# A change to a kernel

A Trainium2 kernel in Tile for eight cores. Each change is traced through the code before it is run; then its result is given, and at the end why.

## The inputs

From the reference program:

~~~python
D_MODEL = 1024
BATCH = 1
SEQ = 2048
DEPTH = 2
N_A_LAYERS = DEPTH // 2
N_B_LAYERS = DEPTH - N_A_LAYERS
LRU_WIDTH = D_MODEL * 3 // 2
LRU_BLOCKS = 16
LRU_BLOCK_W = LRU_WIDTH // LRU_BLOCKS
CONV_WIDTH = 4
LRU_C = 8.0
N_Q_HEADS = 16
N_KV_HEADS = 2
GROUP = N_Q_HEADS // N_KV_HEADS
HEAD_DIM = 64
ATT_WIDTH = N_Q_HEADS * HEAD_DIM
WINDOW = 128
BLOCK = 128
EPS = 1e-6
kernel_name = "yoco_rglru_swa_sink_alibi_trunk"
_drawn_inputs = setup_float32
def setup_float32(seed: int = 0) -> dict:
    key = jax.random.key(0)
    ks = jax.random.split(key, 20)
    nA, nB, R, D = N_A_LAYERS, N_B_LAYERS, LRU_WIDTH, D_MODEL
    f32 = jnp.float32
    nrm = lambda k, shape, s: jax.random.normal(k, shape, f32) * s
    x = jax.random.normal(ks[0], (BATCH, SEQ, D), f32)
    a_norm_g = 1.0 + nrm(ks[1], (nA, D), 0.02)
    a_w_in = nrm(ks[2], (nA, D, 2 * R), D ** -0.5)
    a_conv_w = nrm(ks[3], (nA, CONV_WIDTH, R), CONV_WIDTH ** -0.5)
    a_conv_b = nrm(ks[4], (nA, R), 0.01)
    a_gate_r_w = nrm(ks[5], (nA, LRU_BLOCKS, LRU_BLOCK_W, LRU_BLOCK_W), LRU_BLOCK_W ** -0.5)
    a_gate_r_b = nrm(ks[6], (nA, R), 0.01)
    a_gate_i_w = nrm(ks[7], (nA, LRU_BLOCKS, LRU_BLOCK_W, LRU_BLOCK_W), LRU_BLOCK_W ** -0.5)
    a_gate_i_b = nrm(ks[8], (nA, R), 0.01)
    a8 = jax.random.uniform(ks[9], (nA, R), f32, 0.9, 0.999)
    a0 = a8 ** (1.0 / LRU_C)
    a_lambda = jnp.log(a0) - jnp.log1p(-a0)
    a_w_out = nrm(ks[10], (nA, R, D), R ** -0.5)
    kv_norm_g = 1.0 + nrm(ks[11], (D,), 0.02)
    w_kv = nrm(ks[12], (D, 2 * N_KV_HEADS * HEAD_DIM), D ** -0.5)
    k_norm_g = 1.0 + nrm(ks[13], (HEAD_DIM,), 0.02)
    b_norm_g = 1.0 + nrm(ks[14], (nB, D), 0.02)
    b_w_in = nrm(ks[15], (nB, D, 2 * ATT_WIDTH), D ** -0.5)
    q_norm_g = 1.0 + nrm(ks[16], (nB, HEAD_DIM), 0.02)
    sinks = nrm(ks[17], (nB, N_Q_HEADS), 0.5)
    b_w_out = nrm(ks[18], (nB, ATT_WIDTH, D), ATT_WIDTH ** -0.5)
    return {"x": x, "a_norm_g": a_norm_g, "a_w_in": a_w_in, "a_conv_w": a_conv_w,
            "a_conv_b": a_conv_b, "a_gate_r_w": a_gate_r_w, "a_gate_r_b": a_gate_r_b,
            "a_gate_i_w": a_gate_i_w, "a_gate_i_b": a_gate_i_b, "a_lambda": a_lambda,
            "a_w_out": a_w_out, "kv_norm_g": kv_norm_g, "w_kv": w_kv, "k_norm_g": k_norm_g,
            "b_norm_g": b_norm_g, "b_w_in": b_w_in, "q_norm_g": q_norm_g, "sinks": sinks,
            "b_w_out": b_w_out}
def setup_float32(seed=0):
    import zlib
    import numpy as np
    out = dict(_drawn_inputs(seed))
    spreads = {}
    factors = {'a_norm_g': 5.232,
     'a_gate_r_b': 8.0,
     'a_gate_i_b': 8.0,
     'kv_norm_g': 8.0,
     'k_norm_g': 8.0,
     'b_norm_g': 8.0,
     'q_norm_g': 8.0,
     'sinks': 64.0}
    for name, (base, spread) in spreads.items():
        noise = np.random.default_rng([zlib.crc32(name.encode()), seed]).standard_normal(out[name].shape)
        drawn = base * np.exp(spread * noise) if base else spread * noise
        out[name] = __import__('jax').numpy.asarray(drawn.astype(out[name].dtype))
    for name, factor in factors.items():
        out[name] = (out[name] * factor).astype(out[name].dtype)
    return out
def setup_inputs():
    return {k: jnp.asarray(v).astype(jnp.bfloat16) for k, v in setup_float32(0).items()}
~~~

## The kernel

This version passes the check below.

~~~python
import numpy as np
import ml_dtypes
import concourse.bass as bass
import concourse.tile as tile
from concourse import mybir
from concourse.libnrt import (
    PhysicalAddress,
    get_dma_mask_from_physical,
    logical_to_physical_core_id,
)
from concourse.kernels.custom_comms.operand import DstId, remote_transfer
_N_CORES = 8
F32 = mybir.dt.float32
BF = mybir.dt.bfloat16
F16 = mybir.dt.float16
ACT = mybir.ActivationFunctionType
ALU = mybir.AluOpType
X = mybir.AxisListType.X
D = 1024
R = 1536
T = 256
SQ2 = float(np.sqrt(2.0))
EPS = 1e-6
NEG = -float(2.0**100)
GROUPS = [list(range(8))]
C_ID, C_B = 0, 128
C_W = 384
(RW_CONVW, RW_CONVB, RW_BR, RW_BI, RW_LAM, RW_GA, RW_GKV, RW_GB) = (
    0, 48, 60, 72, 84, 96, 104, 112)
RW_N = 104
def input_shard_spec():
    return {}
def _route(arm, dst_rank):
    rank = arm.logical % 8
    src, dst = (
        logical_to_physical_core_id(arm.logical - rank + r, arm.node_id_4, trn_type="TRN2")
        for r in (rank, dst_rank))
    return PhysicalAddress.from_phys(dst), get_dma_mask_from_physical(src, dst)
def _send(arm, dst_rank, sem, src, dst):
    pa, mask = _route(arm, dst_rank)
    return remote_transfer(dst_ids=[DstId(rid=pa.rid, pnc=pa.pnc)], dma_engine_mask=mask,
                           remote_sem=sem.sem, src=src, dst=dst)
def _engines(src_rank, dst_rank):
    src, dst = (logical_to_physical_core_id(r, 0, trn_type="TRN2") for r in (src_rank, dst_rank))
    return bin(get_dma_mask_from_physical(src, dst)).count("1")
def _const_table():
    t = np.zeros((128, C_W), np.float32)
    t[:, C_ID:C_ID + 128] = np.eye(128, dtype=np.float32)
    q = np.arange(128)[:, None] + 128
    k = np.arange(256)[None, :]
    dist = q - k
    t[:, C_B:C_B + 256] = np.where((dist >= 0) & (dist < 128), -dist, NEG)
    return t.astype(ml_dtypes.bfloat16)
def _flag_table():
    t = np.zeros((8, 128, 16), np.float32)
    for r in range(8):
        t[r, :, r] = 1.0
        t[r, :, 9] = 32.0 if r > 0 else 0.0
        t[r, :, 10] = 0.0 if r > 0 else NEG
    return t
def kernel(tc: tile.TileContext, ins: dict, outs: list) -> None:
    nc = tc.nc
    V, S, G, PE, SP = nc.vector, nc.scalar, nc.gpsimd, nc.tensor, nc.sync
    out = outs[0]
    const_d = nc.inline_tensor(_const_table(), name="const_tab")
    flag_d = nc.inline_tensor(_flag_table(), name="flag_tab")
    x = ins["x"][0]
    pid = SP.partition_id()
    MS0 = tc.manual_schedule(engines={mybir.EngineType.Pool, mybir.EngineType.DVE})
    MS0.__enter__()
    P1 = tc.sbuf_pool(name="persist", bufs=1)
    P1e = P1.__enter__()
    PS = tc.psum_pool(name="ps", bufs=1)
    PSe = PS.__enter__()
    def ps2(shape, dt=F32):
        return PSe.tile(shape, dt, tag="two", bufs=2, name="ps_two")
    def ps1(shape, dt=F32):
        return PSe.tile(shape, dt, tag="one", bufs=4, name="ps_one")
    PA = tc.sbuf_pool(name="pa", bufs=1)
    PAe = PA.__enter__()
    xt = P1e.tile([128, 2, D], BF, name="xt")
    xh = P1e.tile([3, D], BF, name="xh")
    rows = P1e.tile([128, 128], BF, name="rows")
    flags = P1e.tile([128, 16], F32, name="flags")
    cst = P1e.tile([128, C_W], BF, name="cst")
    gqk = P1e.tile([128, 2], BF, name="gqk")
    sinkb = P1e.tile([128, 16], BF, name="sinkb")
    w1 = [P1e.tile([128, 8, 384], BF, tag=f"W1{g}", bufs=1, name=f"w1_{g}") for g in range(4)]
    w2 = [P1e.tile([128, 8, 768], BF, tag=f"W2{g}", bufs=1, name=f"w2_{g}") for g in range(2)]
    wkv = P1e.tile([128, 8, 256], F16, name="wkv")
    wb = P1e.tile([128, 8, 2048], F16, name="wb")
    def load_rows(eng, at, ap, n):
        eng.dma_start(rows[at:at + n, :], ap)
    V.memset(rows[:], 0.0)
    rows2 = P1e.tile([16, 128], BF, name="rows2")
    S.dma_start(cst[:], const_d[:, :])
    load_rows(S, RW_GA, ins["a_norm_g"][0].rearrange("(t p) -> t p", p=128), 8)
    load_rows(S, RW_CONVW, ins["a_conv_w"][0].rearrange("k (t p) -> (k t) p", p=128), 48)
    load_rows(G, RW_CONVB, ins["a_conv_b"][0].rearrange("(t p) -> t p", p=128), 12)
    load_rows(G, RW_BR, ins["a_gate_r_b"][0].rearrange("(t p) -> t p", p=128), 12)
    load_rows(G, RW_BI, ins["a_gate_i_b"][0].rearrange("(t p) -> t p", p=128), 12)
    load_rows(G, RW_LAM, ins["a_lambda"][0].rearrange("(t p) -> t p", p=128), 12)
    prev = (pid + 7) % 8
    SP.dma_start(xt[:, 0, :], x[bass.ds(pid * 256, 128), :])
    SP.dma_start(xh[:], x[bass.ds(prev * 256 + 253, 3), :])
    SP.dma_start(xt[:, 1, :], x[bass.ds(pid * 256 + 128, 128), :])
    SP.dma_start(flags[:], flag_d[bass.ds(pid, 1), :, :].rearrange("o p f -> (o p) f"))
    KT_BASE = {0: 0, 1: 256, 2: 640}
    KT_OT0 = {0: 0, 1: 0, 2: 1}
    bd = {}
    pieces = [(0, 0, 96, 0, 0), (1, 0, 32, 0, 96), (1, 32, 64, 1, 0),
              (2, 0, 64, 1, 64), (2, 64, 32, 2, 0), (3, 0, 96, 2, 32)]
    for nm in "ri":
        bd[nm] = PAe.tile([128, 4, 896], BF, name=f"bd_{nm}")
        V.memset(bd[nm][:], 0.0)
    win = ins["a_w_in"][0].rearrange("(k p) c -> p k c", p=128)
    def load_w1(g):
        SP.dma_start(w1[g][:], win[:, :, g * 384:(g + 1) * 384])
    def load_w2(g):
        SP.dma_start(w2[g][:], win[:, :, R + g * 768:R + (g + 1) * 768])
    load_w2(0)
    load_w1(0)
    load_w1(1)
    for nm in "ri":
        wsrc = ins[f"a_gate_{nm}_w"][0].rearrange("(g b) i j -> i g b j", b=4)
        for (b, r0, n, kt, p0) in pieces:
            c0 = KT_BASE[kt] + 96 * b - 128 * KT_OT0[kt]
            SP.dma_start(bd[nm][p0:p0 + n, :, c0:c0 + 96], wsrc[r0:r0 + n, :, b, :])
    load_w1(2)
    load_w1(3)
    SP.dma_start(wkv[:].bitcast(BF), ins["w_kv"][:].rearrange("(k p) c -> p k c", p=128))
    SP.dma_start(rows2[0:8, :], ins["kv_norm_g"][:].rearrange("(t p) -> t p", p=128))
    SP.dma_start(rows2[8:16, :], ins["b_norm_g"][0].rearrange("(t p) -> t p", p=128))
    for hf in range(2):
        pr = slice(hf * 64, hf * 64 + 64)
        SP.dma_start(gqk[pr, 0:1], ins["q_norm_g"][0].unsqueeze(1))
        SP.dma_start(gqk[pr, 1:2], ins["k_norm_g"][:].unsqueeze(1))
    SP.dma_start(sinkb[:], ins["sinks"][0].partition_broadcast(128))
    wbs = ins["b_w_in"][0].rearrange("(k p) c -> p k c", p=128)
    wos = ins["a_w_out"][0].rearrange("(k p) c -> p k c", p=128)
    wobs = ins["b_w_out"][0].rearrange("(k p) c -> p k c", p=128)
    def load_wb(g):
        SP.dma_start(wb[:, 2 * g:2 * g + 2, :].bitcast(BF), wbs[:, 2 * g:2 * g + 2, :])
    for g in range(4):
        load_wb(g)
    load_w2(1)
    wo, wob = {}, {}
    def load_wo(g):
        wo[g] = P1e.tile([128, 3, D], BF, tag=f"W1{g}", bufs=1, name=f"wo_{g}")
        SP.dma_start(wo[g][:], wos[:, 3 * g:3 * g + 3, :])
    def load_wob(g):
        wob[g] = P1e.tile([128, 4, D], BF, tag=f"W2{g}", bufs=1, name=f"wob_{g}")
        SP.dma_start(wob[g][:], wobs[:, 4 * g:4 * g + 4, :])
    ident = cst[:, C_ID:C_ID + 128]
    id16 = P1e.tile([128, 128], F16, name="id16")
    V.tensor_copy(id16[:], ident)
    mhalf = P1e.tile([128, 8], F32, name="mhalf")
    V.memset(mhalf[:], -0.5)
    hT = PAe.tile([128, 8, 259], F16, name="hT")
    srcs = [(0, xt[:, 0, :], 128), (1, xt[:, 1, :], 128), (2, xh[:], 3)]
    sst, rst, xns = {}, {}, []
    def n_sq(i):
        t, src, n = srcs[i]
        sq = P1e.tile([128, D], BF, tag="sqscr", bufs=1, name="sqscr")
        sst[i] = P1e.tile([128, 1], F32, tag="ss", bufs=4, name="ss")
        V.scalar_tensor_tensor(sq[:n, :], src, 1.0, src, ALU.mult, ALU.mult,
                               accum_out=sst[i][:n, :])
        V.tensor_scalar(sst[i][:n, :], sst[i][:n, :], D * EPS, None, ALU.add)
        rst[i] = P1e.tile([128, 1], F32, tag="rs", bufs=4, name="rs")
        G.tensor_tensor(rst[i][:n, :], sst[i][:n, :], mhalf[:n, 0:1], ALU.pow)
    def n_xn(i):
        t, src, n = srcs[i]
        xn = P1e.tile([128, D], F16, tag="xn", bufs=2, name="xn")
        mul = flags[:3, 9:10] if t == 2 else 32.0
        V.tensor_scalar(xn[:n, :], src, rst[i][:n, 0:1], mul, ALU.mult, ALU.mult)
        xns.append((t, xn, n))
    n_sq(0)
    n_sq(1)
    n_xn(0)
    n_sq(2)
    n_xn(1)
    vec_ps = ps1([128, 128], BF)
    PE.transpose(vec_ps[:], rows[:], ident)
    vec = P1e.tile([128, RW_N], F32, name="vec")
    V.tensor_copy(vec[:], vec_ps[:, 0:RW_N])
    def row(base, i):
        return vec[:, base + i:base + i + 1]
    for i_ in range(3):
        if i_ == 2:
            n_xn(2)
        t, xn, n = xns[i_]
        off = 0 if t == 2 else 3 + t * 128
        m = 4 if t == 2 else 128
        tp = ps1([128, 8, m], F16)
        for k in range(8):
            PE.transpose(tp[:, k, 0:n], xn[:n, k * 128:(k + 1) * 128], id16[:n, :n])
        V.tensor_tensor(hT[:, :, off:off + n], tp[:, :, 0:n],
                        vec[:, RW_GA:RW_GA + 8].unsqueeze(2).to_broadcast([128, 8, n]),
                        ALU.mult)
    dg = PAe.tile([128, 12, 4, 128], F16, name="dg")
    def diag(g, eng):
        for ti in range(3 * g, 3 * g + 3):
            for k in range(4):
                if eng is S:
                    S.activation(dg[:, ti, k, :], ident, ACT.Copy, scale=row(RW_CONVW, 12 * k + ti))
                else:
                    eng.tensor_scalar(dg[:, ti, k, :], ident, row(RW_CONVW, 12 * k + ti), None,
                                      ALU.mult)
    sqb = P1e.tile([128, 1], F32, name="sqb")
    G.memset(sqb[:], 0.25)
    lam = vec[:, RW_LAM:RW_LAM + 12]
    sp_t = P1e.tile([128, 4, 12], F32, name="sp_t")
    V.tensor_scalar(sp_t[:, 0, :], lam, -1.0, 0.0, ALU.mult, ALU.max)
    V.scalar_tensor_tensor(sp_t[:, 1, :], lam, -1.0, lam, ALU.mult, ALU.min)
    S.activation(sp_t[:, 2, :], sp_t[:, 1, :], ACT.Exp)
    S.activation(sp_t[:, 3, :], sp_t[:, 2, :], ACT.Ln, bias=1.0)
    cc = P1e.tile([128, 12], F32, name="cc")
    ch = P1e.tile([128, 12], F32, name="ch")
    V.tensor_tensor(cc[:], sp_t[:, 0, :], sp_t[:, 3, :], ALU.add)
    V.tensor_scalar(ch[:], cc[:], -4.0, None, ALU.mult)
    V.tensor_scalar(cc[:], cc[:], -8.0, None, ALU.mult)
    hbr = P1e.tile([128, 24], F32, name="hbr")
    V.tensor_scalar(hbr[:], vec[:, RW_BR:RW_BR + 24], 0.5, None, ALU.mult)
    a_all = PAe.tile([128, 12, T], F32, name="a_all")
    b_all = PAe.tile([128, 12, T], F16, name="b_all")
    sg = PAe.tile([128, 12, T], F16, name="sg")
    sumtr = P1e.tile([128, 12], F32, name="sumtr")
    cx = [P1e.tile([128, 12], F32, name=f"cx{h}") for h in range(2)]
    cxt = [P1e.tile([12, 128], F32, name=f"cxt{h}") for h in range(2)]
    rx = [P1e.tile([12, 8, 128], F32, name=f"rx{h}") for h in range(2)]
    carry = P1e.tile([128, 12], F32, name="carry")
    id32 = P1e.tile([128, 128], F32, name="id32")
    G.tensor_copy(id32[:], ident)
    xcs = {}
    xbs = {}
    def a_proj(ti):
        g, j = ti // 3, ti % 3
        if j == 0:
            xbs[g] = PAe.tile([128, 3, 259], F16, tag="xb", bufs=2, name="xb")
            xcs[g] = PAe.tile([128, 3, T], F16, tag="xc", bufs=2, name="xc")
        pt = ps1([128, 259])
        for k in range(8):
            PE.matmul(pt[:], w1[g][:, k, j * 128:(j + 1) * 128], hT[:, k, :],
                      start=k == 0, stop=k == 7)
        V.tensor_copy(xbs[g][:, j, :], pt[:])
    def a_conv(ti):
        g, j = ti // 3, ti % 3
        pc = ps1([128, T])
        for k in range(4):
            PE.matmul(pc[:], dg[:, ti, k, :], xbs[g][:, j, k:k + T], start=k == 0, stop=k == 3)
        V.tensor_scalar(xcs[g][:, j, :], pc[:], row(RW_CONVB, ti), None, ALU.add)
    a2s, ixs, tis = {}, {}, {}
    def a_gate(g, ot):
        xc = xcs[g]
        if ot == 0:
            tis[g] = PAe.tile([128, 3, T], F16, tag="ti", bufs=2, name="ti_t")
        ti_t = tis[g]
        tile_i = 3 * g + ot
        pt = ps2([128, 2, 512])
        kts = [kt for kt in range(3) if KT_OT0[kt] <= ot <= (1 if kt == 0 else 2)]
        for gi, nm in enumerate(("r", "i")):
            for kt in kts:
                c0 = KT_BASE[kt] + (ot - KT_OT0[kt]) * 128
                PE.matmul(pt[:, gi, 0:T], bd[nm][:, g, c0:c0 + 128], xc[:, kt, :],
                          start=kt == kts[0], stop=kt == kts[-1])
        tr = PAe.tile([128, T], F32, tag="tr", bufs=3, name="tr")
        S.activation(tr[:], pt[:, 0, 0:T], ACT.Tanh, bias=hbr[:, tile_i:tile_i + 1], scale=0.5,
                     accum_out=sumtr[:, tile_i:tile_i + 1])
        S.activation(ti_t[:, ot, :], pt[:, 1, 0:T], ACT.Tanh,
                     bias=hbr[:, 12 + tile_i:13 + tile_i], scale=0.5)
        S.activation(a_all[:, tile_i, :], tr[:], ACT.Exp, bias=ch[:, tile_i:tile_i + 1],
                     scale=ch[:, tile_i:tile_i + 1])
    def a_ix(g):
        a2s[g] = PAe.tile([128, 3, T], F32, tag="a2", bufs=2, name="a2")
        G.tensor_tensor(a2s[g][:], a_all[:, 3 * g:3 * g + 3, :], a_all[:, 3 * g:3 * g + 3, :],
                        ALU.mult)
        ixs[g] = PAe.tile([128, 3, T], F16, tag="ix", bufs=2, name="ix")
        V.scalar_tensor_tensor(ixs[g][:], tis[g][:], 1.0, xcs[g][:], ALU.add, ALU.mult)
    def a_tot(hf):
        sl = slice(6 * hf, 6 * hf + 6)
        lt = P1e.tile([128, 6], F32, tag="lt", bufs=2, name="lt")
        V.scalar_tensor_tensor(lt[:], sumtr[:, sl], float(T), ch[:, sl], ALU.add, ALU.mult)
        S.activation(cx[hf][:, 0:6], lt[:], ACT.Exp)
    sqs = {}
    def a_sqrt(g):
        sqs[g] = PAe.tile([128, 3, T], F16, tag="s", bufs=2, name="s")
        S.activation(sqs[g][:], a2s[g][:], ACT.Sqrt, bias=sqb[:, 0:1], scale=-0.25)
    def a_b(g):
        s, ix = sqs[g], ixs[g]
        V.tensor_tensor(b_all[:, 3 * g:3 * g + 3, :], ix[:], s[:], ALU.mult)
        hf, j0 = g // 2, 6 + 3 * (g % 2)
        for j in range(3):
            sc = PAe.tile([128, T], F32, tag="sc", bufs=2, name="sc")
            V.tensor_tensor_scan(sc[:], a_all[:, 3 * g + j, :], b_all[:, 3 * g + j, :],
                                 0.0, ALU.mult, ALU.add)
            V.tensor_copy(cx[hf][:, j0 + j:j0 + j + 1], sc[:, T - 1:T])
    def exch_t(hf):
        tp = ps1([12, 128])
        PE.transpose(tp[:], cx[hf][:], id32[:])
        V.tensor_copy(cxt[hf][:], tp[:])
    def exchange(hf):
        with tc.collective(replica_groups=GROUPS, shared_outs=[rx[hf][:]], sems=1) as c:
            inc = c.remote_dma_broadcast_einops(rx[hf][:], cxt[hf][:],
                                                remote_sem=c.sems[0], repeat="R p f -> S p R f")
            c.wait_inc(c.sems[0], inc, acquire=[rx[hf][:]])
    d0 = P1e.tile([128, 6, 9], F32, name="d0")
    d1 = P1e.tile([128, 6, 9], F32, name="d1")
    G.memset(d0[:], 0.0)
    G.memset(d1[:], 0.0)
    def prefix(hf):
        rp = ps1([128, 8, 12])
        for r in range(8):
            PE.transpose(rp[:, r, :], rx[hf][:, r, :], id32[:12, :12])
        V.tensor_copy(d0[:, :, 1:9], rp[:, :, 0:6].rearrange("p r t -> p t r"))
        V.tensor_copy(d1[:, :, 1:9], rp[:, :, 6:12].rearrange("p r t -> p t r"))
        pc = P1e.tile([128, 6, 9], F32, tag="pc", bufs=2, name="pc")
        V.tensor_tensor_scan(pc[:].rearrange("p t r -> p (t r)"),
                             d0[:].rearrange("p t r -> p (t r)"),
                             d1[:].rearrange("p t r -> p (t r)"), 0.0, ALU.mult, ALU.add)
        V.tensor_tensor(pc[:], pc[:], flags[:, 0:9].unsqueeze(1).to_broadcast([128, 6, 9]),
                        ALU.mult)
        V.tensor_reduce(carry[:, 6 * hf:6 * hf + 6], pc[:], X, ALU.add)
    def a_gproj(pt, t0, n):
        for u in range(n):
            ti = t0 + u
            for k in range(8):
                PE.matmul(pt[:, u, :], w2[ti // 6][:, k, (ti % 6) * 128:(ti % 6 + 1) * 128],
                          hT[:, k, 3:259], start=k == 0, stop=k == 7)
    def silu(pt, t0, n):
        S.activation(sg[:, t0:t0 + n, :], pt[:], ACT.Silu)
    diag(2, G)
    diag(3, G)
    MS0.__exit__(None, None, None)
    diag(0, S)
    for u in range(3):
        gp = ps1([128, 2, T])
        a_gproj(gp, 2 * u, 2)
        silu(gp, 2 * u, 2)
    diag(1, S)
    v2_ps = ps1([128, 16], BF)
    PE.transpose(v2_ps[:], rows2[:], ident[:16, :16])
    vec2 = P1e.tile([128, 16], F32, name="vec2")
    V.tensor_copy(vec2[:], v2_ps[:])
    wkv_b, wb_b = wkv[:].bitcast(BF), wb[:].bitcast(BF)
    for k in range(8):
        G.tensor_scalar(wkv[:, k, :], wkv_b[:, k, :], vec2[:, k:k + 1], None, ALU.mult)
    sid = P1e.tile([128, 8, 128], BF, name="sid")
    for i in range(8):
        G.tensor_scalar(sid[:, i, :], ident, 2.0 ** -(i + 1), None, ALU.mult)
    gq2 = P1e.tile([128, 1], F32, name="gq2")
    gk = P1e.tile([128, 1], F32, name="gk")
    V.tensor_scalar(gq2[0:64, :], gqk[0:64, 0:1], 0.125 / SQ2, None, ALU.mult)
    V.tensor_scalar(gq2[64:128, :], gqk[64:128, 0:1], 0.125, None, ALU.mult)
    V.tensor_copy(gk[:], gqk[:, 1:2])
    negc = P1e.tile([128, 2, 2], F32, name="negc")
    V.memset(negc[:, :, 0:1], -SQ2)
    V.memset(negc[:, :, 1:2], -1.0)
    sink = P1e.tile([128, 16], F32, name="sink")
    V.tensor_copy(sink[:], sinkb[:])
    nsink = P1e.tile([128, 16], F32, name="nsink")
    V.tensor_scalar(nsink[:], sink[:], -1.0, None, ALU.mult)
    btab = P1e.tile([128, 2, 2, 256], BF, name="btab")
    for d in range(2):
        G.tensor_scalar(btab[:, 0, d, 0:128], cst[:, C_B:C_B + 128], flags[:, 10:11], None, ALU.add)
        G.tensor_copy(btab[:, 0, d, 128:256], cst[:, C_B + 128:C_B + 256])
        G.tensor_copy(btab[:, 1, d, :], cst[:, C_B:C_B + 256])
    def wbscale(k):
        V.tensor_scalar(wb[:, k, :], wb_b[:, k, :], vec2[:, 8 + k:9 + k], None, ALU.mult)
    for i in range(12):
        a_proj(i)
        if i >= 2:
            a_conv(i - 2)
        if i == 5:
            a_gate(0, 0)
            a_gate(0, 1)
        if i == 6:
            a_gate(0, 2)
            a_ix(0)
        if i == 8:
            a_gate(1, 0)
            a_gate(1, 1)
            wbscale(0)
        if i == 9:
            a_gate(1, 2)
            a_tot(0)
            a_sqrt(0)
            a_ix(1)
            wbscale(1)
        if i == 10:
            a_sqrt(1)
            a_b(0)
        if i == 11:
            a_gate(2, 0)
            a_b(1)
    for g in range(4):
        load_wo(g)
    load_wob(0)
    a_conv(10)
    a_gate(2, 1)
    a_conv(11)
    a_gate(2, 2)
    exch_t(0)
    exchange(0)
    a_ix(2)
    a_gate(3, 0)
    gps = [ps1([128, 2, T]) for _ in range(3)]
    a_gproj(gps[0][:, 0:1], 6, 1)
    a_gate(3, 1)
    a_gproj(gps[0][:, 1:2], 7, 1)
    a_gate(3, 2)
    a_tot(1)
    a_sqrt(2)
    a_ix(3)
    a_sqrt(3)
    wbscale(2)
    a_gproj(gps[1], 8, 2)
    prefix(0)
    xo = [ps2([128, 2, 512]) for _ in range(2)]
    ys = {}
    def hsy(ti):
        hs = PAe.tile([128, T], F16, tag="hs", bufs=3, name="hs")
        V.tensor_tensor_scan(hs[:], a_all[:, ti, :], b_all[:, ti, :],
                             carry[:, ti:ti + 1], ALU.mult, ALU.add)
        ys[ti] = PAe.tile([128, T], F16, tag="y", bufs=6, name="y")
        V.tensor_tensor(ys[ti][:], hs[:], sg[:, ti, :], ALU.mult)
    def wo_mm(ti, t):
        for n in range(2):
            PE.matmul(xo[t][:, n, :], ys[ti][:, t * 128:(t + 1) * 128],
                      wo[ti // 3][:, ti % 3, n * 512:(n + 1) * 512], start=ti == 0, stop=ti == 11)
    a_gproj(gps[2], 10, 2)
    load_wob(1)
    for ti in range(3):
        hsy(ti)
        wo_mm(ti, 0)
        wo_mm(ti, 1)
    for u in range(3):
        silu(gps[u], 6 + 2 * u, 2)
    a_b(2)
    a_b(3)
    exch_t(1)
    exchange(1)
    for ti in range(3, 6):
        hsy(ti)
        wo_mm(ti, 0)
        wo_mm(ti, 1)
    wbscale(3)
    prefix(1)
    for ti in range(6, 12):
        hsy(ti)
        wo_mm(ti, 1)
    for k in range(4, 8):
        wbscale(k)
    for ti in range(6, 12):
        wo_mm(ti, 0)
    PA.__exit__(None, None, None)
    PB = tc.sbuf_pool(name="pb", bufs=1)
    PBe = PB.__enter__()
    snd = PBe.tile([128, 640], F16, name="snd")
    kv0 = PBe.tile([128, 640], F16, name="kv0")
    kvp = PBe.tile([128, 640], F16, name="kvp")
    kvb = [kvp, kv0, snd]
    kz = [b[:, 0:512].rearrange("p (g l k) -> p g l k", g=2, l=2) for b in kvb]
    vz = [b[:, 512:640].rearrange("p (g d) -> p g d", g=2) for b in kvb]
    G.memset(snd[:], 0.0)
    G.memset(kv0[:], 0.0)
    G.memset(kvp[:], 0.0)
    x1 = P1e.tile([128, 2, D], F16, name="x1")
    xT = P1e.tile([128, 8, T], F16, name="xT")
    rs32 = PBe.tile([128, 2], F32, name="rs32")
    ssx = PBe.tile([128, 2], F32, name="ssx")
    e1 = PBe.tile([128, 2], F32, name="e1")
    def x1_add(t):
        for n in range(2):
            V.tensor_tensor(x1[:, t, n * 512:(n + 1) * 512], xo[t][:, n, :],
                            xt[:, t, n * 512:(n + 1) * 512], ALU.add)
    def x1_t(t):
        tp = ps1([128, 8, 128], F16)
        for k in range(8):
            PE.transpose(tp[:, k, :], x1[:, t, k * 128:(k + 1) * 128], id16[:])
        V.tensor_copy(xT[:, 0:4, t * 128:(t + 1) * 128], tp[:, 0:4, :])
        S.activation(xT[:, 4:8, t * 128:(t + 1) * 128], tp[:, 4:8, :], ACT.Copy)
    def ms_t(t):
        sq = P1e.tile([128, D], BF, tag="sqscr", bufs=1, name="sqscr")
        S.activation(sq[:], x1[:, t, :], ACT.Square, accum_out=ssx[:, t:t + 1])
        V.tensor_scalar(rs32[:, t:t + 1], ssx[:, t:t + 1], D * EPS, None, ALU.add)
        V.tensor_scalar(e1[:, t:t + 1], ssx[:, t:t + 1], EPS / D, EPS * EPS, ALU.mult, ALU.add)
        G.tensor_tensor(rs32[:, t:t + 1], rs32[:, t:t + 1], mhalf[:, 0:1], ALU.pow)
        V.tensor_scalar(rs32[:, t:t + 1], rs32[:, t:t + 1], 32.0, None, ALU.mult)
    def kv_t(t):
        kp = ps1([128, 256])
        for k in range(8):
            PE.matmul(kp[:], xT[:, k, t * 128:(t + 1) * 128], wkv[:, k, :],
                      start=k == 0, stop=k == 7)
        ssk = PBe.tile([128, 2], F32, tag="ssk", bufs=2, name="ssk")
        rk = PBe.tile([128, 2], F32, tag="rk", bufs=2, name="rk")
        sqk = PBe.tile([128, 128], BF, tag="sqk", bufs=2, name="sqk")
        for g in range(2):
            S.activation(sqk[:, g * 64:g * 64 + 64], kp[:, g * 64:g * 64 + 64], ACT.Square,
                         accum_out=ssk[:, g:g + 1])
        V.tensor_scalar(rk[:], ssk[:], 1.0 / 64, e1[:, t:t + 1], ALU.mult, ALU.add)
        G.tensor_tensor(rk[:], rk[:], mhalf[:, 0:2], ALU.pow)
        V.tensor_scalar(kvb[1 + t][:, 512:640], kp[:, 128:256], rs32[:, t:t + 1], None, ALU.mult)
        return kp, rk
    def ktrans(t, kpr):
        kp, rk = kpr
        k16 = PBe.tile([128, 2, 2, 64], F16, tag="k16", bufs=2, name="k16")
        for g in range(2):
            V.tensor_scalar(k16[:, g], kp[:, g * 64:g * 64 + 64].unsqueeze(1)
                            .to_broadcast([128, 2, 64]), rk[:, g:g + 1], None, ALU.mult)
        ktp = ps1([128, 2, 128], F16)
        for g in range(2):
            PE.transpose(ktp[:, g, :], k16[:, g].rearrange("p d c -> p (d c)"), id16[:])
        for l in range(2):
            pr = slice(64 * l, 64 * l + 64)
            V.tensor_scalar(kz[1 + t][pr, :, l, :], ktp[pr, :, :], gk[pr, 0:1], None, ALU.mult)
    qT = PBe.tile([128, 8, T], F16, name="qT")
    sgb = PBe.tile([128, 2, 2, 512], F16, name="sgb")
    def qproj(t, n):
        pt = ps1([128, 8, 64])
        for k in range(8):
            PE.matmul(pt[:].rearrange("p h d -> p (h d)"), xT[:, k, t * 128:(t + 1) * 128],
                      wb[:, k, n * 512:(n + 1) * 512], start=k == 0, stop=k == 7)
        sq = PBe.tile([128, 8, 64], BF, tag="sq", bufs=2, name="sq")
        S.activation(sq[:], pt[:], ACT.Square)
        sh = PBe.tile([128, 8], F32, tag="sh", bufs=2, name="sh")
        V.tensor_reduce(sh[:], sq[:], X, ALU.add)
        V.tensor_scalar(sh[:], sh[:], 1.0 / 64, e1[:, t:t + 1], ALU.mult, ALU.add)
        rq = PBe.tile([128, 8], F32, tag="rq", bufs=2, name="rq")
        G.tensor_tensor(rq[:], sh[:], mhalf[:], ALU.pow)
        return pt, rq
    def qtrans(t, n, qn):
        pt, rq = qn
        qn = PBe.tile([128, 8, 64], F16, tag="qn", bufs=2, name="qn")
        V.tensor_tensor(qn[:], pt[:], rq[:].unsqueeze(2).to_broadcast([128, 8, 64]), ALU.mult)
        qtp = ps1([128, 4, 128], F16)
        for i in range(4):
            PE.transpose(qtp[:, i, :], qn[:, 2 * i:2 * i + 2, :].rearrange("p h d -> p (h d)"),
                         id16[:])
        S.activation(qT[:, 4 * n:4 * n + 4, t * 128:(t + 1) * 128], qtp[:], ACT.Copy,
                     scale=gq2[:, 0:1])
    def gate(t, n):
        pt = ps1([128, 512])
        for k in range(8):
            PE.matmul(pt[:], xT[:, k, t * 128:(t + 1) * 128],
                      wb[:, k, 1024 + n * 512:1024 + (n + 1) * 512], start=k == 0, stop=k == 7)
        S.activation(sgb[:, t, n, :], pt[:], ACT.Silu, scale=rs32[:, t:t + 1])
    x1_add(1)
    x1_t(1)
    x1_add(0)
    ms_t(1)
    k1 = kv_t(1)
    x1_t(0)
    q10 = qproj(1, 0)
    ms_t(0)
    k0 = kv_t(0)
    ktrans(1, k1)
    q11 = qproj(1, 1)
    ktrans(0, k0)
    with tc.collective(replica_groups=GROUPS, shared_outs=[kvp[:]], sems=2) as c:
        passed = c.remote_sem_update_broadcast(c.sems[1]).ins
        for arm in tc.SwitchCoreId([mybir.EngineType.Pool], n=512):
            rank = arm.logical % 8
            if rank < 7:
                c.remote_dma_fused([_send(arm, rank + 1, c.sems[0], snd[:], kvp[:])])
            if rank > 0:
                c.wait_inc(c.sems[0], _engines(rank - 1, rank), acquire=[kvp[:]])
        c.wait_inc(c.sems[1], passed.remote_sem_inc(), acquire=[kvp[:]])
    q00 = qproj(0, 0)
    qtrans(1, 0, q10)
    gate(1, 0)
    qtrans(1, 1, q11)
    q01 = qproj(0, 1)
    qtrans(0, 0, q00)
    gate(1, 1)
    gate(0, 0)
    qtrans(0, 1, q01)
    gate(0, 1)
    den = PBe.tile([128, 2, 16], F32, name="den")
    nm = PBe.tile([128, 2, 16], F32, name="nm")
    rden = PBe.tile([128, 2, 16], F32, name="rden")
    ybs, ops_ = {}, {}
    for blk in range(2):
        ybs[blk] = PBe.tile([128, 2, 8, 64], F16, name=f"yb{blk}")
    def scores(blk, hg, hb):
        pi0 = 4 * hg + 2 * hb
        h0 = 2 * pi0
        st_ = ps2([128, 2, 2, 256])
        for u in range(2):
            pi = pi0 + u
            PE.matmul(st_[:, u, :, :], sid[:, pi, :], btab[:, blk, :, :], start=True, stop=False)
            for kb in range(2):
                PE.matmul(st_[:, u, :, kb * 128:(kb + 1) * 128],
                          qT[:, pi, blk * 128:(blk + 1) * 128],
                          kz[blk + kb][:, hg, :, :], start=False, stop=kb == 1)
        mx = PBe.tile([128, 4], F32, tag="mx", bufs=3, name="mx")
        V.tensor_reduce(mx[:], st_[:].rearrange("p u l k -> p (u l) k"), X, ALU.max)
        V.tensor_tensor(mx[:], mx[:], negc[:].rearrange("p a b -> p (a b)"), ALU.mult)
        V.tensor_tensor(nm[:, blk, h0:h0 + 4], mx[:], nsink[:, h0:h0 + 4], ALU.min)
        p = PBe.tile([128, 4, 256], F16, tag="p", bufs=3, name="p")
        for q in range(4):
            S.activation(p[:, q, :], st_[:, q // 2, q % 2, :], ACT.Exp,
                         bias=nm[:, blk, h0 + q:h0 + q + 1],
                         scale=SQ2 if q % 2 == 0 else 1.0,
                         accum_out=den[:, blk, h0 + q:h0 + q + 1])
        return p
    def ptrans(p):
        ptp = ps1([128, 4, 2, 128], F16)
        for q in range(4):
            for kb in range(2):
                PE.transpose(ptp[:, q, kb, :], p[:, q, kb * 128:(kb + 1) * 128], id16[:])
        pT = PBe.tile([128, 4, 2, 128], F16, tag="pT", bufs=3, name="pT")
        V.tensor_copy(pT[:, 0:2], ptp[:, 0:2])
        S.activation(pT[:, 2:4], ptp[:, 2:4], ACT.Copy)
        return pT
    def pv(blk, hg, hb, pT):
        if hb == 0:
            ops_[blk, hg] = ps1([128, 8, 64])
        o = ops_[blk, hg]
        for q in range(4):
            for kb in range(2):
                PE.matmul(o[:, 4 * hb + q, :], pT[:, q, kb, :], vz[blk + kb][:, hg, :],
                          start=kb == 0, stop=kb == 1)
        if hb == 0:
            return
        hs8 = slice(8 * hg, 8 * hg + 8)
        yb = ybs[blk]
        es = PBe.tile([128, 8], F32, tag="es", bufs=2, name="es")
        V.tensor_tensor(es[:], nm[:, blk, hs8], sink[:, hs8], ALU.add)
        S.activation(es[:], es[:], ACT.Exp)
        V.tensor_tensor(es[:], es[:], den[:, blk, hs8], ALU.add)
        V.reciprocal(rden[:, blk, hs8], es[:])
        V.tensor_tensor(yb[:, hg], o[:], rden[:, blk, hs8].unsqueeze(2).to_broadcast([128, 8, 64]),
                        ALU.mult)
        V.tensor_tensor(yb[:, hg].rearrange("p h d -> p (h d)"),
                        yb[:, hg].rearrange("p h d -> p (h d)"), sgb[:, blk, hg, :], ALU.mult)
    def wout_half(blk, hg, op):
        ytp = ps1([128, 4, 128], F16)
        ybf = ybs[blk][:, hg].rearrange("p h d -> p (h d)")
        for k in range(4):
            PE.transpose(ytp[:, k, :], ybf[:, k * 128:(k + 1) * 128], id16[:])
        yT = PBe.tile([128, 4, 128], F16, tag="yTh", bufs=2, name="yTh")
        V.tensor_copy(yT[:, 0:2], ytp[:, 0:2])
        S.activation(yT[:, 2:4], ytp[:, 2:4], ACT.Copy)
        for n in range(2):
            for k in range(4):
                PE.matmul(op[:, n, :], yT[:, k, :], wob[hg][:, k, n * 512:(n + 1) * 512],
                          start=hg == 0 and k == 0, stop=hg == 1 and k == 3)
            if hg == 1:
                V.tensor_tensor(o16s[blk, n][:], op[:, n, :], x1[:, blk, n * 512:(n + 1) * 512],
                                ALU.add)
    def wout(blk):
        ytp = ps1([128, 8, 128], F16)
        ybf = ybs[blk][:].rearrange("p a h d -> p (a h d)")
        for k in range(8):
            PE.transpose(ytp[:, k, :], ybf[:, k * 128:(k + 1) * 128], id16[:])
        yT = PBe.tile([128, 8, 128], F16, tag="yT", bufs=2, name="yT")
        V.tensor_copy(yT[:, 0:4], ytp[:, 0:4])
        S.activation(yT[:, 4:8], ytp[:, 4:8], ACT.Copy)
        for n in range(2):
            op = ps1([128, 512])
            for k in range(8):
                PE.matmul(op[:], yT[:, k, :], wob[k // 4][:, k % 4, n * 512:(n + 1) * 512],
                          start=k == 0, stop=k == 7)
            V.tensor_tensor(o16s[blk, n][:], op[:], x1[:, blk, n * 512:(n + 1) * 512],
                            ALU.add)
    gts = {(blk, n): PBe.tile([128, 7, 512], BF, name=f"gt{blk}{n}")
           for blk in (1, 0) for n in range(2)}
    o16s = {(blk, n): PBe.tile([128, 512], BF, name=f"o16_{blk}{n}")
            for blk in (1, 0) for n in range(2)}
    units = [(b, hg, hb) for b in (1, 0) for hg in range(2) for hb in range(2)]
    ps, pts = {0: scores(*units[0])}, {}
    for i in range(9):
        if i < 7:
            ps[i + 1] = scores(*units[i + 1])
        if i == 7:
            op0 = ps2([128, 2, 512])
            wout_half(0, 0, op0)
        if i < 8:
            pts[i] = ptrans(ps.pop(i))
        if i > 0:
            pv(*units[i - 1], pts.pop(i - 1))
        if i == 5:
            wout(1)
    wout_half(0, 1, op0)
    with tc.collective(replica_groups=GROUPS, shared_outs=[g[:] for g in gts.values()],
                       sems=4) as c:
        for arm in tc.SwitchCoreId([mybir.EngineType.Pool], n=512):
            rank = arm.logical % 8
            if rank == 0:
                c.wait_entry_barrier(synchronizes=[g[:] for g in gts.values()])
            for i, (key, g) in enumerate(gts.items()):
                if rank:
                    c.remote_dma_fused([_send(arm, 0, c.sems[i], o16s[key][:], g[:, rank - 1, :])])
                else:
                    c.wait_inc(c.sems[i], sum(_engines(r, 0) for r in range(1, 8)), acquire=[g[:]])
    dst = out[0].rearrange("(r t p) c -> p r t c", r=8, t=2)
    for (blk, n), g in gts.items():
        SP.dma_start(dst[:, 0, blk, n * 512:(n + 1) * 512], o16s[blk, n][:], cond=(pid == 0))
        SP.dma_start(dst[:, 1:8, blk, n * 512:(n + 1) * 512], g[:], cond=(pid == 0))
    PB.__exit__(None, None, None)
    PS.__exit__(None, None, None)
    P1.__exit__(None, None, None)
~~~

## The check

Each version is built for the chip and then run in the instruction-level simulator with its race detector on. The run must end, and the outputs must be finite and agree with the reference within bounds. A version can fail by a data race, a semaphore race, a deadlock, NaN or inf, wrong values, a read of memory that it has not written, or a refusal by the build. The simulator fills memory that was never written with NaN and refuses most reads of bytes that still belong to an earlier tile. Tile gives a tile its slot at its first write; tiles of one tag take their slots in the order in which the code first writes them, while other ready work may be reordered; a deadlock over slots is found when the kernel is built.

## Change 1, to the kernel above

~~~diff
--- before.py
+++ after.py
@@ -96,8 +96,8 @@
     S.dma_start(cst[:], const_d[:, :])
     load_rows(S, RW_GA, ins["a_norm_g"][0].rearrange("(t p) -> t p", p=128), 8)
     load_rows(S, RW_CONVW, ins["a_conv_w"][0].rearrange("k (t p) -> (k t) p", p=128), 48)
-    load_rows(G, RW_CONVB, ins["a_conv_b"][0].rearrange("(t p) -> t p", p=128), 12)
-    load_rows(G, RW_BR, ins["a_gate_r_b"][0].rearrange("(t p) -> t p", p=128), 12)
+    load_rows(S, RW_CONVB, ins["a_conv_b"][0].rearrange("(t p) -> t p", p=128), 12)
+    load_rows(S, RW_BR, ins["a_gate_r_b"][0].rearrange("(t p) -> t p", p=128), 12)
     load_rows(G, RW_BI, ins["a_gate_i_b"][0].rearrange("(t p) -> t p", p=128), 12)
     load_rows(G, RW_LAM, ins["a_lambda"][0].rearrange("(t p) -> t p", p=128), 12)
     prev = (pid + 7) % 8
@@ -117,7 +117,9 @@
     def load_w1(g):
         SP.dma_start(w1[g][:], win[:, :, g * 384:(g + 1) * 384])
     def load_w2(g):
-        SP.dma_start(w2[g][:], win[:, :, R + g * 768:R + (g + 1) * 768])
+        for c in range(3):
+            SP.dma_start(w2[g][:, :, c * 256:(c + 1) * 256],
+                         win[:, :, R + g * 768 + c * 256:R + g * 768 + (c + 1) * 256])
     load_w2(0)
     load_w1(0)
     load_w1(1)
@@ -159,26 +161,32 @@
     hT = PAe.tile([128, 8, 259], F16, name="hT")
     srcs = [(0, xt[:, 0, :], 128), (1, xt[:, 1, :], 128), (2, xh[:], 3)]
     sst, rst, xns = {}, {}, []
-    def n_sq(i):
+    def n_sq(i, eng):
         t, src, n = srcs[i]
         sq = P1e.tile([128, D], BF, tag="sqscr", bufs=1, name="sqscr")
         sst[i] = P1e.tile([128, 1], F32, tag="ss", bufs=4, name="ss")
-        V.scalar_tensor_tensor(sq[:n, :], src, 1.0, src, ALU.mult, ALU.mult,
-                               accum_out=sst[i][:n, :])
+        if eng is V:
+            V.scalar_tensor_tensor(sq[:n, :], src, 1.0, src, ALU.mult, ALU.mult,
+                                   accum_out=sst[i][:n, :])
+        else:
+            S.activation(xnd[i][:n, :], src, ACT.Square, accum_out=sst[i][:n, :])
         V.tensor_scalar(sst[i][:n, :], sst[i][:n, :], D * EPS, None, ALU.add)
         rst[i] = P1e.tile([128, 1], F32, tag="rs", bufs=4, name="rs")
         G.tensor_tensor(rst[i][:n, :], sst[i][:n, :], mhalf[:n, 0:1], ALU.pow)
+    xnd = {i: P1e.tile([128, D], F16, tag=f"xn{i % 2}", bufs=1, name=f"xn{i}") for i in range(2)}
+    xnd[2] = PAe.tile([3, D], F16, name="xnh")
     def n_xn(i):
         t, src, n = srcs[i]
-        xn = P1e.tile([128, D], F16, tag="xn", bufs=2, name="xn")
+        xn = xnd[i]
         mul = flags[:3, 9:10] if t == 2 else 32.0
         V.tensor_scalar(xn[:n, :], src, rst[i][:n, 0:1], mul, ALU.mult, ALU.mult)
         xns.append((t, xn, n))
-    n_sq(0)
-    n_sq(1)
+    n_sq(0, V)
+    n_sq(1, S)
+    n_sq(2, S)
     n_xn(0)
-    n_sq(2)
     n_xn(1)
+    n_xn(2)
     vec_ps = ps1([128, 128], BF)
     PE.transpose(vec_ps[:], rows[:], ident)
     vec = P1e.tile([128, RW_N], F32, name="vec")
@@ -186,16 +194,17 @@
     def row(base, i):
         return vec[:, base + i:base + i + 1]
     for i_ in range(3):
-        if i_ == 2:
-            n_xn(2)
         t, xn, n = xns[i_]
         off = 0 if t == 2 else 3 + t * 128
         m = 4 if t == 2 else 128
         tp = ps1([128, 8, m], F16)
         for k in range(8):
             PE.transpose(tp[:, k, 0:n], xn[:n, k * 128:(k + 1) * 128], id16[:n, :n])
-        V.tensor_tensor(hT[:, :, off:off + n], tp[:, :, 0:n],
-                        vec[:, RW_GA:RW_GA + 8].unsqueeze(2).to_broadcast([128, 8, n]),
+        k0 = 4 if t == 1 else 0
+        for k in range(k0):
+            S.activation(hT[:, k, off:off + n], tp[:, k, 0:n], ACT.Copy, scale=row(RW_GA, k))
+        V.tensor_tensor(hT[:, k0:8, off:off + n], tp[:, k0:8, 0:n],
+                        vec[:, RW_GA + k0:RW_GA + 8].unsqueeze(2).to_broadcast([128, 8 - k0, n]),
                         ALU.mult)
     dg = PAe.tile([128, 12, 4, 128], F16, name="dg")
     def diag(g, eng):
@@ -254,6 +263,7 @@
         xc = xcs[g]
         if ot == 0:
             tis[g] = PAe.tile([128, 3, T], F16, tag="ti", bufs=2, name="ti_t")
+            a2s[g] = PAe.tile([128, 3, T], F32, tag="a2", bufs=2, name="a2")
         ti_t = tis[g]
         tile_i = 3 * g + ot
         pt = ps2([128, 2, 512])
@@ -263,17 +273,15 @@
                 c0 = KT_BASE[kt] + (ot - KT_OT0[kt]) * 128
                 PE.matmul(pt[:, gi, 0:T], bd[nm][:, g, c0:c0 + 128], xc[:, kt, :],
                           start=kt == kts[0], stop=kt == kts[-1])
-        tr = PAe.tile([128, T], F32, tag="tr", bufs=3, name="tr")
+        tr = PAe.tile([128, T], F32, tag="tr", bufs=2, name="tr")
         S.activation(tr[:], pt[:, 0, 0:T], ACT.Tanh, bias=hbr[:, tile_i:tile_i + 1], scale=0.5,
                      accum_out=sumtr[:, tile_i:tile_i + 1])
         S.activation(ti_t[:, ot, :], pt[:, 1, 0:T], ACT.Tanh,
                      bias=hbr[:, 12 + tile_i:13 + tile_i], scale=0.5)
         S.activation(a_all[:, tile_i, :], tr[:], ACT.Exp, bias=ch[:, tile_i:tile_i + 1],
                      scale=ch[:, tile_i:tile_i + 1])
+        G.tensor_tensor(a2s[g][:, ot, :], a_all[:, tile_i, :], a_all[:, tile_i, :], ALU.mult)
     def a_ix(g):
-        a2s[g] = PAe.tile([128, 3, T], F32, tag="a2", bufs=2, name="a2")
-        G.tensor_tensor(a2s[g][:], a_all[:, 3 * g:3 * g + 3, :], a_all[:, 3 * g:3 * g + 3, :],
-                        ALU.mult)
         ixs[g] = PAe.tile([128, 3, T], F16, tag="ix", bufs=2, name="ix")
         V.scalar_tensor_tensor(ixs[g][:], tis[g][:], 1.0, xcs[g][:], ALU.add, ALU.mult)
     def a_tot(hf):
@@ -331,19 +339,17 @@
     diag(2, G)
     diag(3, G)
     MS0.__exit__(None, None, None)
+    MS1 = tc.manual_schedule(engines={mybir.EngineType.Pool, mybir.EngineType.Activation})
+    MS1.__enter__()
     diag(0, S)
     for u in range(3):
         gp = ps1([128, 2, T])
         a_gproj(gp, 2 * u, 2)
         silu(gp, 2 * u, 2)
     diag(1, S)
-    v2_ps = ps1([128, 16], BF)
-    PE.transpose(v2_ps[:], rows2[:], ident[:16, :16])
-    vec2 = P1e.tile([128, 16], F32, name="vec2")
-    V.tensor_copy(vec2[:], v2_ps[:])
     wkv_b, wb_b = wkv[:].bitcast(BF), wb[:].bitcast(BF)
-    for k in range(8):
-        G.tensor_scalar(wkv[:, k, :], wkv_b[:, k, :], vec2[:, k:k + 1], None, ALU.mult)
+    def wbscale(k):
+        V.tensor_scalar(wb[:, k, :], wb_b[:, k, :], vec2[:, 8 + k:9 + k], None, ALU.mult)
     sid = P1e.tile([128, 8, 128], BF, name="sid")
     for i in range(8):
         G.tensor_scalar(sid[:, i, :], ident, 2.0 ** -(i + 1), None, ALU.mult)
@@ -364,13 +370,15 @@
         G.tensor_scalar(btab[:, 0, d, 0:128], cst[:, C_B:C_B + 128], flags[:, 10:11], None, ALU.add)
         G.tensor_copy(btab[:, 0, d, 128:256], cst[:, C_B + 128:C_B + 256])
         G.tensor_copy(btab[:, 1, d, :], cst[:, C_B:C_B + 256])
-    def wbscale(k):
-        V.tensor_scalar(wb[:, k, :], wb_b[:, k, :], vec2[:, 8 + k:9 + k], None, ALU.mult)
     for i in range(12):
         a_proj(i)
         if i >= 2:
             a_conv(i - 2)
         if i == 5:
+            v2_ps = ps1([128, 16], BF)
+            PE.transpose(v2_ps[:], rows2[:], ident[:16, :16])
+            vec2 = P1e.tile([128, 16], F32, name="vec2")
+            V.tensor_copy(vec2[:], v2_ps[:])
             a_gate(0, 0)
             a_gate(0, 1)
         if i == 6:
@@ -383,11 +391,13 @@
         if i == 9:
             a_gate(1, 2)
             a_tot(0)
+            a_ix(1)
             a_sqrt(0)
-            a_ix(1)
+            a_sqrt(1)
+            for k in range(8):
+                G.tensor_scalar(wkv[:, k, :], wkv_b[:, k, :], vec2[:, k:k + 1], None, ALU.mult)
             wbscale(1)
         if i == 10:
-            a_sqrt(1)
             a_b(0)
         if i == 11:
             a_gate(2, 0)
@@ -399,18 +409,18 @@
     a_gate(2, 1)
     a_conv(11)
     a_gate(2, 2)
-    exch_t(0)
-    exchange(0)
     a_ix(2)
     a_gate(3, 0)
     gps = [ps1([128, 2, T]) for _ in range(3)]
     a_gproj(gps[0][:, 0:1], 6, 1)
+    exch_t(0)
+    exchange(0)
     a_gate(3, 1)
     a_gproj(gps[0][:, 1:2], 7, 1)
     a_gate(3, 2)
     a_tot(1)
+    a_ix(3)
     a_sqrt(2)
-    a_ix(3)
     a_sqrt(3)
     wbscale(2)
     a_gproj(gps[1], 8, 2)
@@ -418,7 +428,7 @@
     xo = [ps2([128, 2, 512]) for _ in range(2)]
     ys = {}
     def hsy(ti):
-        hs = PAe.tile([128, T], F16, tag="hs", bufs=3, name="hs")
+        hs = PAe.tile([128, T], F16, tag="hs", bufs=2, name="hs")
         V.tensor_tensor_scan(hs[:], a_all[:, ti, :], b_all[:, ti, :],
                              carry[:, ti:ti + 1], ALU.mult, ALU.add)
         ys[ti] = PAe.tile([128, T], F16, tag="y", bufs=6, name="y")
@@ -452,6 +462,7 @@
         wbscale(k)
     for ti in range(6, 12):
         wo_mm(ti, 0)
+    MS1.__exit__(None, None, None)
     PA.__exit__(None, None, None)
     PB = tc.sbuf_pool(name="pb", bufs=1)
     PBe = PB.__enter__()
~~~

### Trace

1. The diff, in order.
   - Two `load_rows` DMAs move from `G` to `S`; they write `rows` 48..83.
   - `load_w2` becomes three 256-column DMAs.
   - `n_sq` takes an engine. Squares 1 and 2 run on `S` with `xnd[i]` as dump. Tag `xn` (bufs=2) becomes `xn0`, `xn1` and a PA tile `xnh`.
   - For t=1, `hT` k=0..3 are written by `S` and k=4..7 by `V`.
   - `a2` is allocated and written per `ot` in `a_gate`. `tr` goes from 3 to 2 bufs, `hs` from 3 to 2.
   - `MS1` fixes Pool and Activation order up to `PA.__exit__`.
   - `v2_ps`/`vec2` move to i==5, the `wkv` scaling to i==9, `wbscale` is defined earlier.
   - `a_sqrt(1)` moves from i==10 to i==9; `a_ix(3)` goes before `a_sqrt(2)`; `exch_t(0)`/`exchange(0)` go after the first `gps[0]` matmuls.

   (Correction of the first line: rows 48 are `RW_CONVB`..59 and `RW_BR` 60..71, so 48..71.)

2. Row loads. `V.memset(rows[:], 0.0)` precedes them and Tile tracks the overlap, so each DMA waits for the memset whichever queue issues it. `PE.transpose(vec_ps[:], rows[:], ident)` reads the whole tile and so waits for all the loads. Both are tile dependencies, independent of queue.

3. `load_w2`: chunks 0:256, 256:512, 512:768 cover 768 columns, and the source offset R + g*768 + c*256 matches. For g=1, c=2 the end is 1536+768+768=3072, the width of `a_w_in`. Nothing is left unwritten.

4. Are the new squares legal, and are names bound? `xnd` is assigned after `def n_sq` but before `n_sq(0, V)`. `S.activation(xnd[1][:128], src, ACT.Square, accum_out=...)` reads bf16 SBUF and writes F16 SBUF; a square of a unit normal is far below the F16 maximum. `accum_out` is F32. Then `n_xn(1)` overwrites `xnd[1]`: a write after write that Tile tracks, and also ordered through sst → `pow` → `rst`. `xnh` has 3 partitions, used only as `[:3]`. With `id16[:3,:3]` the transpose is the same as before.

5. `sqscr` tiles for i=1 and 2 are created and never written. Does that hold the single slot until `ms_t`? A tile takes its slot at its first write; these have none, so only i=0 occupies it, and its release follows its own accessor.

6. DVE order in MS0: square 0, add 0, add 1 (waits ACT), add 2 (waits ACT), xn 0 (waits Pool pow 0), xn 1, xn 2. Pool order: pow 0, pow 1, pow 2. ACT's squares need only `xt`/`xh`. No arrow returns to a later DVE instruction. The squares' dump tiles wait for nothing. `vec` and the `tp` tiles follow; four tiles of `one` (vec_ps, tp0, tp1, tp2) fit four slots.

7. `hT` split: for t=1, `tp` is 8*128*2 = 2048 B, one bank, read by ACT and DVE. The Trainium skill's PSUM page says two engines reading one bank × quadrant at once collide. Tile's bank tracking serializes two engines on one bank within a tensor. The halves k 0..3 and 4..7 are disjoint and complete. For t=0 and 2, `k0`=0 and `range(0)` is empty. `row(RW_GA, k)` is an F32 [128,1] scale, the same gain as the broadcast.

8. Space, in bytes per partition. P1 before: xt..sinkb 7268, w1 and w2 49152, wkv 4096, wb 32768, rows2/id16/mhalf 544, sqscr/ss/rs 2080, xn 4096, vec to hbr 804, sumtr and cx 144, cxt 1024, rx 8192, carry/id32/lt 608, d0/d1/pc 864, vec2/sid/gq2/gk/negc/sinks 2264, btab 2048, x1 and xT 8192: 124144. PA before: bd 14336, hT 4144, dg 12288, a_all/b_all/sg 24576, xb 3108, xc and ti 6144, tr 3072, a2 6144, ix and s 6144, sc 2048, hs 1536, y 3072: 86612. The total is 210756. The change adds 2048 for `xnh` and removes 1024 (`tr`) and 512 (`hs`): 211268. Padding small tiles to 32 bytes adds about 540, giving about 211.8 thousand against about 212,800. It fits, narrowly.

9. `a2` slots (2). First writes: a_gate(0,0), (1,0), (2,0), (3,0), by Pool. Trip g=2 needs `a2[0]` read by `a_sqrt(0)`; g=3 needs `a_sqrt(1)`. Both are on ACT at i==9, before a_gate(2,0)'s activations at i==11. `a_sqrt(1)` needs Pool's three squares for g=1, the last in a_gate(1,2), issued earlier in Pool order and before the `wkv` scaling. The old i==10 place would also have preceded.

10. Other tags under ACT order. `s` (2): `a_sqrt(2)` needs `a_b(0)` on DVE, which needs ix0 and s0; `a_sqrt(3)` needs `a_b(1)`. `ix` (2): `a_ix(2)` and `a_ix(3)` need the same `a_b` calls. `ti` (2): gate(2,0) needs `a_ix(0)`, gate(3,0) needs `a_ix(1)`. `tr` with 2 bufs has only ACT writers and readers, so tile 3 waits on tile 1's Exp, earlier in ACT order. `hs` with 2 waits on a DVE multiply of an earlier `ti`. `y` keeps 6, enough for ti 6..11.

11. `vec2`: first use is `wbscale(0)` at i==8; it is written at i==5, and the closure takes the kernel's variable. `wkv` scaling at i==9 is the only writer after the load, and `kv_t` reads it after PA. `v2_ps` waits for `rows2` loads on SP, which wait on no compute.

12. PSUM tag `one` around the moved exchange: first writes now run gps[0], tp, gps[1], rp, gps[2]. gps[0] is held until `silu`. Slots at worst: gps0, tp, gps1, rp; gps2 takes `tp`'s slot once `V.tensor_copy(cxt[0])` is done. After rp's copies the three gps hold three slots, leaving one for `exch_t(1)`. `silu(gps[0])` in ACT order follows `a_sqrt(3)`.

13. Could Pool in fixed order deadlock across cores? Pool runs a2(3,0), `exchange(0)` send and wait, a2(3,1), a2(3,2), then `exchange(1)`. The send needs `cxt[0]`: `a_tot(0)` and `a_b(0)`, `a_b(1)`, whose ACT and Pool parts were issued at i≤9. Every core sends before its wait, so each wait is met. `a_sqrt(3)` waits for Pool beyond the exchange, but nothing in `exchange(0)` waits for `a_sqrt(3)`. `exchange(1)` needs `a_b(3)`, hence `a_sqrt(3)`, issued before. How a collective is expanded inside a manual schedule is not printed; the Trainium skill does not say.

14. Weighing: each moved read keeps its writer ahead of it, the fixed orders contain no cycle, and values are algebraically unchanged. The riskiest new access is the Pool write of `a2s[3]` slot 0, closed by `a_sqrt(1)` at i==9. The remaining doubts are about 1 KiB of SBUF room and the collective inside `MS1`. The forecast is that the version will pass.

Verdict before the run: it passes the check (chance of passing: 86 in 100).

### Result

The version passed the check.

## Why change 1 passed

A near version was refused by the build:

~~~text
ValueError: Not enough space for pool "pa" with 86.625 kb per partition, max_allocated=0 in MemoryType.SB. There was 86.125 kb per partition left
Pool allocated at kernel.py:105
~~~

From that version to this one:

~~~diff
--- before.py
+++ after.py
@@ -274,5 +274,5 @@
                 PE.matmul(pt[:, gi, 0:T], bd[nm][:, g, c0:c0 + 128], xc[:, kt, :],
                           start=kt == kts[0], stop=kt == kts[-1])
-        tr = PAe.tile([128, T], F32, tag="tr", bufs=3, name="tr")
+        tr = PAe.tile([128, T], F32, tag="tr", bufs=2, name="tr")
         S.activation(tr[:], pt[:, 0, 0:T], ACT.Tanh, bias=hbr[:, tile_i:tile_i + 1], scale=0.5,
                      accum_out=sumtr[:, tile_i:tile_i + 1])
@@ -429,5 +429,5 @@
     ys = {}
     def hsy(ti):
-        hs = PAe.tile([128, T], F16, tag="hs", bufs=3, name="hs")
+        hs = PAe.tile([128, T], F16, tag="hs", bufs=2, name="hs")
         V.tensor_tensor_scan(hs[:], a_all[:, ti, :], b_all[:, ti, :],
                              carry[:, ti:ti + 1], ALU.mult, ALU.add)
~~~

The place nearest to breaking is SBUF room for pool `pa`. The change adds `xnd[2] = PAe.tile([3, D], F16, name="xnh")`; although it has three partitions, it costs 1024 × 2 = 2048 bytes on every partition. Two lines pay for part of it: `tr` with `bufs=2` saves 256 × 4 = 1024 bytes and `hs` with `bufs=2` saves 256 × 2 = 512.

The near version has both at `bufs=3`. Its message gives 86.625 KiB needed and 86.125 left: 88704 against 88192 bytes, 512 short. Taking off 1536 gives 87168 bytes, 85.125 KiB, so this version fits with 1024 bytes spare. By the same sum the `tr` reduction alone would leave 512 bytes spare, and the `hs` reduction alone would fill the room exactly (neither was run).

The smaller tags stay safe. `tr` is written and read only by `S`, in order, and `hs` is consumed by the next multiply on `V`. The moved `a2s` writes reuse a slot only after `a_sqrt(0)` or `a_sqrt(1)`, both issued at `i == 9`, before the gates of groups 2 and 3.

The deciding rule, that a pool must fit what is left, comes from the message, and its 88704 bytes are reached only by counting `xnh` at its full 2048. The Trainium skill's SBUF page gives the room that all pools share, ≈208 KiB usable per partition.

On a chip. No chip run of this version is shown, and a pass in the simulator leaves that open.

The trace in hindsight. The forecast was right. Step 8 decided it. Its `pa` sum, 86612 + 2048 − 1536 = 87124, becomes exactly 87168 once `hT` (4144 to 4160) and two `xb` (1554 to 1568) are padded to 32 bytes, agreeing with the message.

Step 13 is false in "`exchange(0)` send and wait" on Pool: `c.wait_inc` here only declares a count and executes nothing; the transposes of `rx[hf]` in `prefix` wait. Its no-cycle finding survives.

Step 14 is false in "`a2s[3]` slot 0": by step 9's pairing, `a2s[3]` follows `a2s[1]`, the second slot; `a2s[2]` follows `a2s[0]`.

The pass settles, for the checker, the room doubt, the collective inside `MS1`, and step 5's unwritten `sqscr` tiles, which rested on the slot rule.

To carry over. When a change gives a tile its own allocation in a nearly full pool, count its free-dimension bytes on every partition with 32-byte padding, and subtract exactly what each reduced `bufs` returns. Then check that each reduced tag's last reader is issued before the write that reuses its slot.
